# A change to a kernel

A Trainium2 kernel in raw Bass. Each change is traced through the code before it is run; then its result is given, and at the end why.

## The inputs

From the reference program:

~~~python
D_MODEL = 2048
BATCH = 1
SEQ = 512
DEPTH = 2
DEC_BATCH = 8
DEC_SEQ = 16
PAST_LEN = 128
CHUNK = 64
PLE_DIM = 256
POOL_W = 1024
POOL_WINDOWS = (2, 4, 8, 16)
POOL_GROUPS = len(POOL_WINDOWS)
POOL_GW = POOL_W // POOL_GROUPS
POOL_HIST = max(POOL_WINDOWS) - 1
RET_HEADS = 4
RET_DK = 256
RET_DV = 256
RET_W = RET_HEADS * RET_DV
MIX_W = POOL_W + RET_W
IN_W = 2 * POOL_W + 2 * RET_HEADS * RET_DK + 2 * RET_W
ROPE_BASE = 10000.0
EPS = 1e-6
GN_EPS = 1e-5
kernel_name = 'hymba_pool_retnet_streaming_step'
_drawn_inputs = setup_inputs
def setup_inputs(seed: int = 0) -> dict:
    key = jax.random.key(seed)
    ks = jax.random.split(key, 20)
    f32 = jnp.float32
    nrm = lambda k, s, sc: jax.random.normal(k, s, f32) * sc
    return {
        'x_prompt': nrm(ks[0], (BATCH, SEQ, D_MODEL), 1.0),
        'x_sample': nrm(ks[1], (DEC_BATCH, DEC_SEQ, D_MODEL), 1.0),
        'p_prompt': nrm(ks[2], (DEPTH, BATCH, SEQ, PLE_DIM), 1.0),
        'p_sample': nrm(ks[3], (DEPTH, DEC_BATCH, DEC_SEQ, PLE_DIM), 1.0),
        'state_pool': nrm(ks[4], (DEPTH, DEC_BATCH, POOL_HIST, POOL_W), 1.0),
        'state_ret': nrm(ks[5], (DEPTH, DEC_BATCH, RET_HEADS, RET_DK, RET_DV), 0.1),
        'g_mix': 1.0 + nrm(ks[6], (DEPTH, D_MODEL), 0.02),
        'w_in': nrm(ks[7], (DEPTH, D_MODEL, IN_W), D_MODEL ** -0.5),
        'w_pool': nrm(ks[8], (DEPTH, POOL_GROUPS, POOL_GW, POOL_GW), POOL_GW ** -0.5),
        'pool_scale': 1.0 + nrm(ks[9], (DEPTH, POOL_W), 0.02),
        'g_gn': 1.0 + nrm(ks[10], (DEPTH, RET_W), 0.02),
        'w_out': nrm(ks[11], (DEPTH, MIX_W, D_MODEL), MIX_W ** -0.5),
        'g_ple': 1.0 + nrm(ks[12], (DEPTH, D_MODEL), 0.02),
        'w_pg': nrm(ks[13], (DEPTH, D_MODEL, D_MODEL), D_MODEL ** -0.5),
        'w_ple': nrm(ks[14], (DEPTH, PLE_DIM, D_MODEL), PLE_DIM ** -0.5),
        'g_final': 1.0 + nrm(ks[15], (D_MODEL,), 0.02),
    }
def setup_inputs(seed=0):
    import zlib
    import numpy as np
    out = dict(_drawn_inputs(seed))
    spreads = {}
    factors = {'pool_scale': 6.807, 'g_gn': 6.091, 'g_ple': 8.0, 'g_final': 2.746}
    for name, (base, spread) in spreads.items():
        noise = np.random.default_rng([zlib.crc32(name.encode()), seed]).standard_normal(out[name].shape)
        drawn = base * np.exp(spread * noise) if base else spread * noise
        out[name] = __import__('jax').numpy.asarray(drawn.astype(out[name].dtype))
    for name, factor in factors.items():
        out[name] = (out[name] * factor).astype(out[name].dtype)
    return out
~~~

## The kernel

This version passes the check below. Parts that the changes do not touch are left out, as marked.

~~~python
from contextlib import ExitStack
import concourse.bass as bass
from concourse import mybir
F32 = mybir.dt.float32
F32R = mybir.dt.float32r
ALU = mybir.AluOpType
ACT = mybir.ActivationFunctionType
P = 128
D = 2048
DEPTH = 2
NPT = 4
NP = NPT * P
NT = NPT + 1
TOK = NT * P
SB, SL = 8, 16
HEADS = 4
# ... lines 17 to 21 left out
NW = 512
KT = D // P
PAIRS = KT // 2
EPS, GN_EPS = 1e-6, 1e-5
RET0 = HEADS * DH
G_OUT = D // NW
KINDS = ("uq", "kv", "gt") * HEADS + ("out",) * G_OUT + ("pg",) * G_OUT
G_LAYER = len(KINDS)
# ... lines 30 to 39 left out
def emptied():
    counts, out = {"A": 0, "V": 0}, {}
    for q in range(DEPTH * G_LAYER):
        for t, e in enumerate(EMPTIED_BY[KINDS[q % G_LAYER]]):
# ... lines 44 to 46 left out
def side_units():
    u = []
    for l in range(DEPTH):
        u += [("s", l, 0, j) for j in (1, 2, 3)] if l else []
        u += [("sum", 2 * l), ("row", 2 * l)]
        for h in range(HEADS):
# ... lines 53 to 62 stand in the diff
            u += [("ple", l, g, i) for i in range(NT)]
        u += [("s", l + 1, 0, 0)] if l + 1 < DEPTH else []
    u += [("sum", 2 * DEPTH), ("row", 2 * DEPTH)]
    assert len(set(u)) == len(u)
    return {key: i for i, key in enumerate(u)}
EMPTIED = emptied()
UNIT = side_units()
def ready(*key):
    return UNIT[key] + 1
def freed(*key):
    return UNIT[key] + 3
def count(q, t):
    return EMPTIED[q, t][1]
# ... lines 76 to 80 left out
C_VP = C_D2 + NT
# ... lines 82 to 84 left out
PC = (0, KT, 2 * KT)
PC_LAYER = 3 * KT
PC_FIN = DEPTH * PC_LAYER
STREAMS = (0, 4, 2, 6, 1, 5, 3, 7)
# ... lines 89 to 96 stand in the diff
        def sb(name, shape, dt=F32):
            return ctx.enter_context(nc.sbuf_tensor(name, shape, dt))
        def shared(first, second):
            with nc.sbuf_tensor(*first) as one_tensor:
# ... lines 101 to 104 left out
        def sem(name):
            return ctx.enter_context(nc.semaphore(name))
        HT = sb("HT", [P, KT, NP])
        HS = sb("HS", [P, D])
        Ahi = sb("Ahi", [P, KT, TOK], F32R)
        Alo = sb("Alo", [P, KT, TOK], F32R)
        raw = sb("raw", [P, 2, 2, NW])
        Whi = sb("Whi", [P, 2, 2, NW], F32R)
# ... lines 113 to 119 left out
        XF, X = shared(("XF", [P, 4, NW], F32), ("X", [P, 4, NW], F32R))
# ... lines 121 to 127 left out
        ident = sb("ident", [P, P])
        ones = sb("ones", [P, P])
        par = sb("par", [P, PC_FIN + KT])
        primer = sb("primer", [P, 1])
        ssq = sb("ssq", [P, G_OUT])
        ssq2 = sb("ssq2", [P, 2])
        msum = sb("msum", [P, NT])
        ms = sb("ms", [P, NT])
        rstd = sb("rstd", [P, NT])
        mhalf = sb("mhalf", [P, NT])
# ... lines 138 to 146 left out
        wide = (XF[:, 0:2], XF[:, 2:4])
        pT = XF[:].rearrange("p a n -> p (a n)")[:, 0:2 * TOK].rearrange("p (c n) -> p c n", c=2)
        wple_hi, wple_lo = X[:, 0:2], X[:, 2:4]
        kv_hi, kv_lo = stage[:, 0].bitcast(F32R), stage[:, 1].bitcast(F32R)
        wple = Ss[:, 0:2].rearrange("p a b c -> p (a b c)").rearrange("p (k n) -> p k n", k=2)
# ... lines 152 to 157 stand in the diff
            return HT[:, HEADS * 2 + 2 * h:HEADS * 2 + 2 * h + 2].rearrange("p a n -> p (a n)") \
                .rearrange("p (t c) -> p t c", t=NPT)
# ... lines 160 to 165 stand in the diff
        tables, settled, zeroed = sem("tables"), sem("settled"), sem("zeroed")
        par_in, ident_in, hs_in, rope_in, cs_in = (sem(n) for n in ("par_in", "ident_in", "hs_in", "rope_in", "cs_in"))
        x_in = [sem(f"x_in{c}") for c in range(len(X_GROUPS))]
        w_landed = [sem("w_landed0"), sem("w_landed1")]
        w_hi, w_lo, w_used = sem("w_hi"), sem("w_lo"), sem("w_used")
        acc_ready = sem("acc_ready")
        acc_out = {"A": sem("acc_out_a"), "V": sem("acc_out_v")}
        side_ready, side_free = sem("side_ready"), sem("side_free")
        a_hi, a_lo, t_high = sem("a_hi"), sem("a_lo"), sem("t_high")
        sq_done, sq_added, ssq_done = sem("sq_done"), sem("sq_added"), sem("ssq_done")
        ms_done, rstd_done, diag_done = sem("ms_done"), sem("rstd_done"), sem("diag_done")
        cs_scaled, rot_done, q_rot, pooled = sem("cs_scaled"), sem("rot_done"), sem("q_rot"), sem("pooled")
        head_in, upool_out = sem("head_in"), sem("upool_out")
        s_in = [sem(f"s_in{j}") for j in range(4)]
        s_out = [sem(f"s_out{j}") for j in range(4)]
        sp_out = sem("sp_out")
        qtm_in, vd_in = sem("qtm_in"), sem("vd_in")
        kv_split, kv_written, kv_stacked = sem("kv_split"), sem("kv_written"), sem("kv_stacked")
        os_ready, os_free = sem("os_ready"), sem("os_free")
        gn_in, gn_pow = sem("gn_in"), sem("gn_pow")
        o_norm, silu_done, mix_done, hs_mix = sem("o_norm"), sem("silu_done"), sem("mix_done"), sem("hs_mix")
        hres_out, res_in = sem("hres_out"), sem("res_in")
        p_in, p_high, p_low = sem("p_in"), sem("p_high"), sem("p_low")
        wple_in, wple_high, wple_low = sem("wple_in"), sem("wple_high"), sem("wple_low")
        sig_done, gated, h_new = sem("sig_done"), sem("gated"), sem("h_new")
# ... lines 191 to 196 stand in the diff
        w_ple_v = a["w_ple"].rearrange("l (k p) c -> l p k c", p=P)
        w_pool_v = a["w_pool"].rearrange("l g (k p) c -> l g p k c", p=P)
        st_v = a["state_ret"].rearrange("l b h (k p) c -> l b h p k c", p=P)
# ... lines 200 to 204 left out
        def settle(e):
            e.sem_inc(settled, 1)
        def load_x(e, c):
            k = slice(*X_GROUPS[c])
            e.dma_start(HT[:, k], a["x_t"][:, k, 0:NP]).then_inc(x_in[c], 16)
            e.dma_start(xs[:, k], a["x_t"][:, k, NP:TOK]).then_inc(x_in[c], 16)
        def x_group(k):
            return next(c for c, (first, end) in enumerate(X_GROUPS) if first <= k < end)
        @block.sync
        def _(sp):
            def load_pair(m):
                q, p = divmod(m, PAIRS)
                l, n = divmod(q, G_LAYER)
                k = order_of(q)[2 * p]
                for kk in range(2):
                    dst = raw[:, p % 2, kk, :]
# ... lines 221 to 223 left out
                    else:
                        g = (n - Q_OUT) % G_OUT
                        src = (w_out_v if n < Q_PG else w_pg_v)[l, :, k + kk, g * NW:(g + 1) * NW]
                    sp.dma_start(dst, src).then_inc(w_landed[p % 2], 16)
            load_pair(0)
            load_x(sp, 1)
# ... lines 230 to 246 stand in the diff
            po.dma_start(ident[:], a["c_ident"]).then_inc(ident_in, 16)
            po.memset(mhalf[:], -0.5).then_inc(zeroed, 1)
            po.memset(ones[:], 1.0).then_inc(zeroed, 1)
# ... lines 250 to 252 left out
            def rsqrt(n):
                po.wait_ge(ms_done, n)
                settle(po)
                nc.gpsimd.tensor_tensor(rstd[:], ms[:], mhalf[:], ALU.pow).then_inc(rstd_done, 1)
            for l in range(DEPTH):
                if l:
                    for c in range(G_OUT):
                        po.wait_ge(h_new, H_NEW * (l - 1) + (2 * c + 1 if c < G_OUT - 1 else H_NEW))
                        settle(po)
                        k = slice(4 * c, 4 * c + 4)
                        po.dma_start(hresT[:, k], HT[:, k]).then_inc(hres_out, 16)
                    po.dma_start(hresS, HS[:]).then_inc(hres_out, 16)
                    po.wait_ge(q_rot, HEADS * l)
# ... lines 266 to 269 left out
                for h in range(HEADS):
# ... lines 271 to 278 left out
                    po.dma_start(hist[0:SB * HIST, :], hist_v[l, :, h * DH:(h + 1) * DH]).then_inc(head_in, 16)
# ... lines 280 to 286 left out
                    def store_state(b):
                        po.wait_ge(side_free, freed("ds", l, h, b))
# ... lines 289 to 292 left out
                    po.wait_ge(acc_out["V"], count(q, 1))
                    settle(po)
                    po.dma_start(a["new_pool_prompt_t"][l, h], Z[:, 0:2, NP - HIST:NP]).then_inc(upool_out, 16)
                    po.wait_ge(acc_out["A"], count(q, NPT))
                    settle(po)
                    for b in range(SB):
                        po.dma_start(a["new_pool_sample"][l, b, :, h * DH:(h + 1) * DH],
                                     Z[b * SL + 1:(b + 1) * SL, NPT, 0:DH]).then_inc(upool_out, 16)
# ... lines 301 to 304 left out
                    po.wait_ge(side_free, freed("d", l, h, NPT - 1))
# ... lines 306 to 309 left out
                    nc.gpsimd.tensor_tensor(gp[:], gv[:], mhalf[:], ALU.pow).then_inc(gn_pow, 1)
# ... lines 311 to 315 left out
                for g in range(G_OUT):
                    if g:
                        po.wait_ge(acc_out["V"], count(l * G_LAYER + Q_OUT + g - 1, NPT))
                    else:
                        po.wait_ge(side_free, freed("ot", l, HEADS - 1, 1))
# ... lines 321 to 323 left out
                    po.dma_start(Z[:, NPT], (hresS if l else xs_v)[:, g * NW:(g + 1) * NW]).then_inc(res_in, 16)
                for j in range(2):
                    po.wait_ge(s_out[j], 32 * HEADS * (l + 1))
                settle(po)
                po.dma_start(wple, w_ple_v[l, :, :, 0:NW]).then_inc(wple_in, 16)
                rsqrt(2 * l + 2)
                for g in range(1, G_OUT):
                    po.wait_ge(wple_low, l * G_OUT + g)
                    settle(po)
                    po.dma_start(wple, w_ple_v[l, :, :, g * NW:(g + 1) * NW]).then_inc(wple_in, 16)
            for dst, cols in ((gfin_lo, slice(0, D // 2)), (gfin_hi, slice(D // 2, D))):
                po.dma_start(dst, a["g_final"][cols].partition_broadcast(P)).then_inc(gfin_in, 16)
            po.wait_ge(gfin_in, 32)
            po.wait_ge(ssq_done, 2 * DEPTH * G_OUT + 3)
            settle(po)
# ... lines 339 to 345 stand in the diff
            po.wait_ge(sp_out, DEPTH * HEADS * 16)
        @block.scalar
        def _(ac):
# ... lines 349 to 351 left out
            ac.dma_start(par[:], a["c_par"]).then_inc(par_in, 16)
# ... lines 353 to 355 left out
            def hi(m):
                if m == DEPTH * G_LAYER * PAIRS:
# ... lines 358 to 361 left out
                nc.scalar.activation(Whi[:, p % 2], raw[:, p % 2], ACT.Copy).then_inc(w_hi, 1)
            def conv_hi(c, i):
                l, part = divmod(c, 3)
                k = ORDERS[part][i]
                scale = par[:, l * PC_LAYER + PC[part] + k:][:, 0:1]
                if c == 0:
                    ac.wait_ge(x_in[x_group(k)], 32)
                    nc.scalar.activation(Ahi[:, k, NP:TOK], xs[:, k], ACT.Copy, scale=scale)
                else:
# ... lines 371 to 374 left out
                    elif part == 1 and k < 2 * HEADS:
                        ac.wait_ge(mix_done, l * 2 * HEADS + k + 1)
                    elif part == 1:
                        ac.wait_ge(side_free, freed("ot", l, k // 2 - HEADS, k % 2))
                    else:
                        ac.wait_ge(acc_out["V"], count(l * G_LAYER + Q_OUT + k // 4, k % 4))
                nc.scalar.activation(Ahi[:, k, 0:NP], HT[:, k], ACT.Copy, scale=scale).then_inc(a_hi, 1)
            def t_hi(l, part, j):
                ac.wait_ge(side_ready, ready("s", l, part, j))
                bank = side[:, UNIT["s", l, part, j] % 2]
                for i, k in enumerate(ORDERS[part][4 * j:4 * j + 4]):
                    col = l * PC_LAYER + PC[part] + k
                    last = nc.scalar.activation(Ahi[:, k, NP:TOK], bank[:, i * P:(i + 1) * P], ACT.Copy,
                                                scale=par[:, col:col + 1])
# ... lines 389 to 394 left out
            def square(nn, k):
# ... lines 396 to 398 left out
                nc.scalar.activation(stage[:, k % 2], HT[:, k], ACT.Square).then_inc(sq_done, 1)
            def square_sample(nn, g):
                ac.wait_ge(sq_added, nn * KT + 4 * g + 3)
                nc.scalar.activation(stage[:, 0], HS[:, g * NW:(g + 1) * NW], ACT.Square, accum_out=ssq[:, g:g + 1]) \
                    .then_inc(ssq_done, 1)
            def squares(nn, g, s, first):
                if s == first and g:
                    ac.wait_ge(ssq_done, nn * G_OUT + g)
# ... lines 407 to 422 left out
            for l in range(DEPTH):
# ... lines 424 to 434 left out
                def kv_and_gates(h, extra=lambda s: None):
# ... lines 436 to 458 left out
                    def decayed_chunk(c):
                        if c >= 2:
                            ac.wait_ge(side_ready, ready("d", l, h, c - 2))
                        nc.scalar.activation(vd[:, c % 2], Z[:, c, DH:NW], ACT.Copy,
                                             scale=head[:, C_VP:C_VP + 1]).then_inc(vd_in, 1)
# ... lines 464 to 480 left out
                    def stack_kv():
                        ac.wait_ge(kv_written, hh * 64 + 64)
                        for i in range(2):
                            ac.dma_start(X[i * STACK_BASE:i * STACK_BASE + STACK].bitcast(F32),
                                         kv_parts[i * (P // 2):(i + 1) * (P // 2)]
                                         .rearrange("(b j) i c -> (j i) b c", j=SL)).then_inc(kv_stacked, 16)
                    def gate_jobs(s):
                        if s == 0:
                            ac.wait_ge(head_in, hh * 48 + 48)
                            ac.wait_ge(acc_out["A"], count(q, NPT))
# ... lines 491 to 496 left out
                    for t in range(NPT):
                        ac.wait_ge(acc_out["V"], count(q + 1, t))
                        nc.scalar.activation(Z[:, t], Z[:, t], ACT.Silu).then_inc(silu_done, 1)
                    empty(q + 1, NPT, stage[:, 0], ACT.Silu, rstd[:, NPT:NT])
                def first_jobs(s):
                    if l == 0:
# ... lines 503 to 506 left out
                        if s >= 4 and s % 2 == 0 and s < 12:
                            g = (s - 4) // 2
                            ac.wait_ge(x_in[x_group(4 * g + 3)], 32)
                            if g:
                                ac.wait_ge(ssq_done, g)
# ... lines 512 to 519 left out
                    else:
                        if s < 4:
                            conv_hi(3 * l, 12 + s)
                        for j in {0: (1,), 2: (2,), 5: (3,)}.get(s, ()):
# ... lines 524 to 530 left out
                ac.wait_ge(rstd_done, 2 * l + 1)
                heads_uq(0)
                for h in range(HEADS - 1):
                    kv_and_gates(h)
                    stream(l * G_LAYER + 3 * h + 3)
                    heads_uq(h + 1)
# ... lines 537 to 551 stand in the diff
                        ac.wait_ge(os_ready, HEADS * (l + 1))
                        nc.scalar.activation(pT_hi[:], pT, ACT.Copy).then_inc(p_high, 1)
                def later_out_jobs(s, g):
                    if s == 3:
                        ac.wait_ge(acc_out["V"], count(l * G_LAYER + Q_OUT + g - 1, NPT))
                        ac.wait_ge(hs_mix, HEADS * (l + 1))
# ... lines 558 to 568 left out
                def split_wple(g):
                    ac.wait_ge(wple_in, (l * G_OUT + g + 1) * 16)
                    if g:
                        ac.wait_ge(side_ready, ready("ple", l, g - 1, NT - 1))
                    else:
                        ac.wait_ge(p_low, l + 1)
                    nc.scalar.activation(wple_hi, wple, ACT.Copy).then_inc(wple_high, 1)
                def pg_jobs(s):
                    if s < 4:
                        conv_hi(3 * l + 2, 12 + s)
                    for j in {0: (1,), 2: (2,), 5: (3,)}.get(s, ()):
                        t_hi(l, 2, j)
                    if s == 3:
                        ac.wait_ge(acc_out["V"], count(l * G_LAYER + Q_PG - 1, NPT))
# ... lines 583 to 587 left out
                def later_pg_jobs(s, g):
                    if s == 0:
                        split_wple(g)
                    if s == 4:
# ... lines 592 to 597 stand in the diff
                        if s == 13:
                            t_hi(l + 1, 0, 0)
                def gates(g):
                    q, n = l * G_LAYER + Q_PG + g, (l * G_OUT + g) * NT
                    for t in range(NPT):
                        ac.wait_ge(acc_out["V"], count(q, t))
                        nc.scalar.activation(stage[:, t % 2], stage[:, t % 2], ACT.Sigmoid).then_inc(sig_done, 1)
                    ac.wait_ge(gated, n + 3)
                    empty(q, NPT, stage[:, 0], ACT.Sigmoid, rstd[:, NPT:NT])
                stream(l * G_LAYER + Q_PG, pg_jobs)
                ac.wait_ge(rstd_done, 2 * l + 2)
# ... lines 609 to 611 left out
                    gates(g)
            for t in range(NPT):
                ac.wait_ge(h_new, H_NEW * (DEPTH - 1) + 6 + t + 1)
                nc.scalar.activation(last_sq[t], HT[:, 12 + t], ACT.Square).then_inc(sq_done, 1)
# ... lines 616 to 623 stand in the diff
            ve.sem_inc(w_lo, 2)
            ve.sem_inc(side_free, 2)
            nc.vector.memset(primer[:], 0.0).then_inc(tables, 1)
            class Chain:
# ... lines 628 to 632 left out
                def wait(self):
                    ve.wait_ge(self.s, self.n)
            pool, rot, gn, gate, mean = (Chain(s) for s in (ch_pool, ch_rot, ch_gn, ch_gate, ch_ms))
            def lo(m):
                if m == DEPTH * G_LAYER * PAIRS:
# ... lines 638 to 645 left out
            def conv_lo(c, i):
                l, part = divmod(c, 3)
                k, col = ORDERS[part][i], l * PC_LAYER + PC[part]
                ve.wait_ge(a_hi, c * KT + i + 1)
                if c == 0:
                    residue(Alo[:, k, NP:TOK], xs[:, k], k, col, Ahi[:, k, NP:TOK])
                residue(Alo[:, k, 0:NP], HT[:, k], k, col, Ahi[:, k, 0:NP]).then_inc(a_lo, 1)
            def t_lo(l, part, j):
                ve.wait_ge(t_high, (3 * l + part - 1) * 4 + j + 1)
# ... lines 655 to 658 left out
                last.then_inc(side_free, 1)
# ... lines 660 to 664 left out
            def evac(key, write):
                ve.wait_ge(side_ready, ready(*key))
                write(side[:, UNIT[key] % 2]).then_inc(side_free, 1)
# ... lines 668 to 671 left out
            def add_square(nn, k):
                j = nn * KT + k
                ve.wait_ge(sq_done, j + 1)
                if k == 0:
                    nc.vector.tensor_copy(sqacc, stage[:, 0]).then_inc(sq_added, 1)
                else:
                    ve.wait_ge(sq_added, j)
                    nc.vector.tensor_tensor(sqacc, sqacc, stage[:, k % 2], ALU.add).then_inc(sq_added, 1)
            def mean_square(nn):
                evac(("sum", nn), copy(msum[:, 0:NPT]))
                ve.wait_ge(ssq_done, nn * G_OUT + G_OUT)
                mean(nc.vector.tensor_tensor(ssq2[:], ssq[:, 0:2], ssq[:, 2:4], ALU.add))
                mean.wait()
                mean(nc.vector.tensor_tensor(msum[:, NPT:NT], ssq2[:, 0:1], ssq2[:, 1:2], ALU.add))
                mean.wait()
                ve.wait_ge(side_free, freed("sum", nn))
                nc.vector.tensor_scalar(ms[:], msum[:], 1.0 / D, EPS, ALU.mult, ALU.add).then_inc(ms_done, 1)
# ... lines 689 to 717 left out
            for l in range(DEPTH):
# ... lines 719 to 753 left out
                            nc.vector.tensor_tensor(HT[:, 2 * HEADS + 2 * h + i], side[:, UNIT["ot", l, h, i] % 2],
                                                    Z[:, 2 + i], ALU.mult).then_inc(side_free, 1)
# ... lines 756 to 759 left out
                def kv_and_gates(h, extra=lambda s: None):
# ... lines 761 to 840 left out
                        evac(("ds", l, h, b), lambda bank: nc.vector.scalar_tensor_tensor(
                            out=state, in0=state, scalar=head[:, C_GS:C_GS + 1], in1=bank,
                            op0=ALU.mult, op1=ALU.add))
# ... lines 844 to 857 left out
                    def gate_jobs(s):
# ... lines 859 to 863 left out
                        if s == 4:
# ... lines 865 to 869 left out
                            nc.vector.tensor_tensor(kv_lo[:, DH:NW], Z[:, NPT, DH:NW],
                                                    kv_hi[:, DH:NW].bitcast(F32), ALU.subtract).then_inc(kv_split, 1)
# ... lines 872 to 890 left out
                        if s == 13:
# ... lines 892 to 894 left out
                            normalize(NPT, osb).then_inc(os_free, 1)
# ... lines 896 to 906 left out
                    for i in range(2):
                        ve.wait_ge(silu_done, hh * NPT + i + 1)
                        nc.vector.tensor_tensor(HT[:, 2 * h + i], HT[:, 2 * h + i], Z[:, i], ALU.mult) \
                            .then_inc(mix_done, 1)
                    both = HS[:].rearrange("p (a b) -> p a b", a=2)[:, :, h * DH:(h + 1) * DH]
                    ve.wait_ge(acc_out["A"], count(q + 1, NPT))
                    nc.vector.tensor_tensor(both, both, stage[:, 0].rearrange("p (a b) -> p a b", a=2), ALU.mult) \
                        .then_inc(hs_mix, 1)
                for h in range(HEADS - 1):
                    kv_and_gates(h)
                    stream(l * G_LAYER + 3 * h + 3, lambda s: turned_output(h, s))
                    heads_uq(h + 1)
# ... lines 919 to 927 stand in the diff
                    q = l * G_LAYER + Q_OUT + g
                    ve.wait_ge(res_in, (l * G_OUT + g + 1) * 32)
                    for t in range(NT):
# ... lines 931 to 934 left out
                        out = HT[:, 4 * g + t] if t < NPT else HS[:, g * NW:(g + 1) * NW]
                        nc.vector.tensor_tensor(out, acc[:, t], Z[:, t], ALU.add).then_inc(acc_out["V"], 1)
                def out_jobs(s):
# ... lines 938 to 944 stand in the diff
                        nc.vector.tensor_tensor(pT_lo[:], pT, pT_hi[:].bitcast(F32), ALU.subtract).then_inc(p_low, 1)
                def later_out_jobs(s, g):
                    if g == 1 and s == 3:
                        ve.wait_ge(s_out[2], 32 * HEADS * (l + 1))
# ... lines 949 to 961 left out
                    add_residual(g)
                def ple(g, i):
                    evac(("ple", l, g, i), copy(Z[:, i]))
# ... lines 965 to 971 stand in the diff
                        if t < NPT:
                            ve.wait_ge(sig_done, n * NPT + t + 1)
                        else:
                            ve.wait_ge(acc_out["A"], count(q, NPT))
                        nc.vector.tensor_tensor(Z[:, t], stage[:, t % 2], Z[:, t], ALU.mult).then_inc(gated, 1)
                    if g:
                        ve.wait_ge(ssq_done, (2 * l + 2) * G_OUT + g)
                    else:
                        ve.wait_ge(ssq_done, (2 * l + 2) * G_OUT)
                    scaled(q, 0, stage[:, 0])
                    scaled(q, 1, stage[:, 1])
                    for t in range(2):
# ... lines 984 to 991 stand in the diff
                    nc.vector.tensor_tensor(tiles, tiles, Z[:, 0:NPT], ALU.add).then_inc(h_new, 1)
                    nc.vector.tensor_tensor(cols, cols, Z[:, NPT], ALU.add).then_inc(h_new, 1)
                def pg_jobs(s):
                    if s < 4:
                        conv_lo(3 * l + 2, 12 + s)
                    for j in {0: (1,), 2: (2,), 5: (3,)}.get(s, ()):
# ... lines 998 to 1000 left out
                    if s == 8:
                        split_wple(0)
                        mean_square(2 * l + 1)
# ... lines 1004 to 1010 left out
                def later_pg_jobs(s, g):
# ... lines 1012 to 1021 left out
                    if g == G_OUT - 1 and l + 1 < DEPTH:
                        if 2 <= s < 14:
                            conv_lo(3 * l + 3, s - 2)
                        if s == 13:
                            t_lo(l + 1, 0, 0)
                stream(l * G_LAYER + Q_PG, pg_jobs)
# ... lines 1028 to 1049 stand in the diff
            def mm(out, lhsT, rhs, start=True, stop=True):
                return nc.tensor.matmul(out, lhsT, rhs, start=start, stop=stop)
            def stream(q, jobs=lambda s: None, first_of=None):
                ks, flipped = order_of(q), KINDS[q % G_LAYER] != "kv"
                def tile(s, t):
                    k = ks[s]
                    p, kk = divmod(s, 2)
                    if s == 0 and q:
                        e, n = EMPTIED[q - 1, t]
                        pe.wait_ge(acc_out[e], n)
                    if first_of and t == 0:
                        pe.wait_ge(a_lo, (first_of[0] * 3 + first_of[1]) * KT + s + 1)
                    if first_of and first_of != (0, 0) and t == NPT and s % 4 == 0:
                        pe.wait_ge(side_free, freed("s", *first_of, s // 4))
                    hi, lo = Whi[:, p % 2, kk], Wlo[:, p % 2, kk]
                    first, last = s == 0, s == KT - 1
                    if flipped and t < NPT:
                        cols = slice(t * P, (t + 1) * P)
# ... lines 1068 to 1089 left out
                tile(KT - 2, 1)
                tile(KT - 1, 1)
                jobs(KT - 1)
                for t in range(2, NT):
                    tile(KT - 2, t)
                    tile(KT - 1, t)
            def unit(*key):
                pe.wait_ge(side_free, UNIT[key] + 1)
                return side[:, UNIT[key] % 2]
            def turn_sample(l, part, j):
                bank = unit("s", l, part, j)
                for i, k in enumerate(ORDERS[part][4 * j:4 * j + 4]):
                    last = nc.tensor.transpose(bank[:, i * P:(i + 1) * P], HS[:, k * P:(k + 1) * P], ident[:])
                last.then_inc(side_ready, 1)
            def sums(nn):
                last_norm = nn == 2 * DEPTH
# ... lines 1106 to 1119 stand in the diff
                pe.wait_ge(diag_done, nn + 1)
                mm(bank, ones[:], diag.rearrange("p t n -> p (t n)")).then_inc(side_ready, 1)
            for l in range(DEPTH):
                def first_jobs(s):
                    if l:
                        for j in {0: (1,), 2: (2,), 5: (3,)}.get(s, ()):
# ... lines 1126 to 1132 left out
                def turn_output(h, s):
                    if s == 2:
                        pe.wait_ge(o_norm, l * HEADS + h + 1)
                        oT = o_tokens(h)
                        for i in range(2):
# ... lines 1138 to 1141 left out
                            last.then_inc(side_ready, 1)
                stream(l * G_LAYER, first_jobs, first_of=(l, 0))
                def kv_and_gates(h, extra=lambda s: None):
                    hh, q = l * HEADS + h, l * G_LAYER + 3 * h + 1
                    def band():
                        bank = unit("band", l, h)
                        r = SB * HIST
                        for ch in range(2):
                            out, cols = bank[:, ch * P:(ch + 1) * P], slice(ch * P, (ch + 1) * P)
                            mm(out, Z[:, NPT, cols], head[:, C_BANDS:C_BANDS + P], stop=False)
                            last = mm(out, hist[0:r, cols], head[0:r, C_HISTS:C_HISTS + P], start=False)
                        last.then_inc(side_ready, 1)
                    def pool_map(i):
# ... lines 1155 to 1160 left out
                        last.then_inc(side_ready, 1)
                    def turn_queries():
# ... lines 1163 to 1166 left out
                        last.then_inc(side_ready, 1)
                    def kv_jobs(s):
                        if s == 3:
                            pe.wait_ge(acc_out["A"], count(q - 1, NPT))
# ... lines 1171 to 1176 left out
                        if s == 6:
                            pe.wait_ge(side_free, freed("band", l, h))
# ... lines 1179 to 1206 left out
                    def update(c):
# ... lines 1208 to 1212 left out
                        last.then_inc(side_ready, 1)
                    def stream_outputs(part):
                        for half in range(2):
                            for j in range(4):
                                b = STREAMS[part * 4 + j]
                                if half == 0:
                                    pe.wait_ge(s_in[j], hh * 32 + 16 * (part + 1))
# ... lines 1220 to 1225 left out
                    def stream_update(b):
# ... lines 1227 to 1234 left out
                        last.then_inc(side_ready, 1)
                    def gate_jobs(s):
# ... lines 1237 to 1242 left out
                        if s == 5:
                            pe.wait_ge(q_rot, hh + 1)
                            pe.wait_ge(side_free, freed("k", l, h, 1))
                            scores(0, range(NPT))
                        if s == 6:
                            pe.wait_ge(side_free, freed("k", l, h, 2))
                            scores(1, (NPT,))
                            pe.wait_ge(side_free, freed("sc", l, h, 0))
                            output(0)
                        if s == 7:
                            update(0)
                            pe.wait_ge(side_free, freed("sc", l, h, 1))
# ... lines 1255 to 1273 left out
                        for b in {13: (5,), 14: (6, 7)}.get(s, ()):
                            stream_update(b)
                        extra(s)
                    stream(q + 1, gate_jobs)
                for h in range(HEADS - 1):
# ... lines 1279 to 1285 stand in the diff
                    for j in {0: (1,), 4: (2,), 9: (3,)}.get(s, ()):
                        if j == 3:
                            pe.wait_ge(hs_mix, (l + 1) * HEADS)
                        turn_sample(l, 1, j)
                    turn_output(HEADS - 1, s)
# ... lines 1291 to 1297 left out
                def ple(g, i):
                    bank = unit("ple", l, g, i)
                    for c in range(2):
                        first, last = c == 0, c == 1
                        if i < NPT:
                            cols = slice(i * P, (i + 1) * P)
# ... lines 1304 to 1310 left out
                    done.then_inc(side_ready, 1)
                def pg_jobs(s):
                    for j in {0: (1,), 2: (2,), 5: (3,)}.get(s, ()):
                        if j == 3:
                            pe.wait_ge(acc_out["V"], count(l * G_LAYER + Q_PG - 1, NPT))
# ... lines 1316 to 1326 left out
                def later_pg_jobs(s, g):
                    if s == 3:
                        pe.wait_ge(wple_low, l * G_OUT + g + 1)
                    if s % 2 and 3 <= s <= 11:
                        ple(g, s // 2 - 1)
                    if g == G_OUT - 1 and l + 1 < DEPTH and s == 13:
# ... lines 1333 to 1342 stand in the diff
    import numpy as np
    n = np.arange(P)
    pos = np.concatenate([np.arange(NP), PAST + np.arange(P) % SL]).astype(np.float32)
# ... lines 1346 to 1348 left out
    rope = np.concatenate([np.cos(ang), np.sin(ang)], axis=1).reshape(NT, P, DH).transpose(1, 0, 2)
    cs = np.stack([np.cos(ang[0:NP]).T, np.sin(ang[0:NP]).T], axis=1)
    head = np.zeros((HEADS, P, C_HEAD))
    b, i = n // SL, n % SL
    same = b[:, None] == b[None, :]
    key_scale = DH ** -0.5
    for h in range(HEADS):
# ... lines 1356 to 1375 left out
def _layouts(inputs):
    import numpy as np
    def columns(prompt, sample):
        rows = np.concatenate([np.asarray(prompt)[..., 0, :, :],
                               np.asarray(sample).reshape(*sample.shape[:-3], SB * SL, sample.shape[-1])], axis=-2)
        parts = rows.reshape(*rows.shape[:-1], rows.shape[-1] // P, P)
        return np.moveaxis(parts, (-1, -2), (0, -2))
    def scales(*names):
        return np.concatenate([np.asarray(inputs[n]) for n in names], axis=-1).reshape(-1, KT, P)
    x_t = columns(inputs["x_prompt"], inputs["x_sample"])
    p_t = columns(inputs["p_prompt"], inputs["p_sample"])
    layers = np.stack([scales("g_mix"), scales("pool_scale", "g_gn"), scales("g_ple")], axis=1)
    par = np.concatenate([layers.reshape(DEPTH * 3 * KT, P), np.asarray(inputs["g_final"]).reshape(KT, P)], axis=0).T
    return {"x_t": x_t, "p_t": p_t, "c_par": par}
def kernel(**inputs):
    import numpy as _np
# ... lines 1392 to 1396 left out
    for name, value in [(n, inputs[n]) for n in _INS] + list(_layouts(inputs).items()) + list(_tables().items()):
        value = _np.ascontiguousarray(value)
        arrays[f"in_{name}"] = value
        a[name] = nc.dram_tensor(f"in_{name}", value.shape, _mybir.dt.from_np(value.dtype), kind="ExternalInput").ap()
    for name, shape in _OUTS:
        a[name] = nc.dram_tensor(f"out_{name}", shape, F32, kind="ExternalOutput").ap()
# ... lines 1403 to 1408 stand in the diff
~~~

## The check

Each version is built for the chip and then run in the instruction-level simulator with its race detector on. The run must end, and the outputs must be finite and agree with the reference within bounds. A version can fail by a data race, a semaphore race, a deadlock, NaN or inf, wrong values, a read of memory that it has not written, or a refusal by the build. The simulator fills memory that was never written with NaN and refuses most reads of bytes that still belong to an earlier tile. The race detector takes semaphore waits and drains, with what follows from them, as order. Queue order serves between TensorE's matmuls and transposes, except in the row-tile case below; on another engine it does not order a compute instruction's write after an earlier compute instruction's read, whatever the distance. It also counts as data races, when nothing orders them, two engines on one PSUM bank and 32-partition quadrant, reads included; two matmuls from different row tiles of one tiling mode into one bank and quadrant; and two Pool instructions in which different Q7 cores both read or both write the same 16 partitions, the cores being counted from each operand's start partition. A wait on an engine's compute instruction covers its earlier compute instructions. Most reads of SBUF or PSUM bytes last written under another tensor's name are refused, padding included.

## Change 1, to the kernel above

~~~diff
--- before.py
+++ after.py
@@ -53,10 +53,11 @@
             u += [("ot", l, h - 1, 0), ("ot", l, h - 1, 1)] if h else []
             u += [("band", l, h), ("map", l, h, 0), ("map", l, h, 1), ("map", l, h, 2), ("qs", l, h)]
             u += [("k", l, h, i) for i in range(3)] + [("sc", l, h, 0), ("sc", l, h, 1)]
-            u += [("o", l, h, 0), ("d", l, h, 0)] + [("ds", l, h, b) for b in range(4)]
+            u += [("o", l, h, 0), ("d", l, h, 0)] + ([("s", l, 1, 0)] if h == HEADS - 1 else [])
+            u += [("ds", l, h, b) for b in range(4)]
             u += [("o", l, h, 1), ("d", l, h, 1), ("o", l, h, 2), ("d", l, h, 2), ("ds", l, h, 4)]
             u += [("o", l, h, 3), ("d", l, h, 3)] + [("ds", l, h, b) for b in range(5, 8)]
-        u += [("s", l, 1, 0), ("s", l, 1, 1), ("ot", l, 3, 0), ("ot", l, 3, 1), ("s", l, 1, 2), ("s", l, 1, 3)]
+        u += [("s", l, 1, 1), ("ot", l, 3, 0), ("ot", l, 3, 1), ("s", l, 1, 2), ("s", l, 1, 3)]
         u += [("s", l, 2, j) for j in range(4)]
         u += [("sum", 2 * l + 1), ("ple", l, 0, 0), ("row", 2 * l + 1)] + [("ple", l, 0, i) for i in range(1, NT)]
         for g in range(1, G_OUT):
@@ -89,8 +90,9 @@
 BLOCK = 2 * SL
 STACK = 3 * SL
 STACK_BASE = 64
-X_GROUPS = ((0, 2), (2, 4), (4, 8), (8, 12), (12, 16))
+X_GROUPS = ((0, 1), (1, 2), (2, 4), (4, 8), (8, 12), (12, 16))
 H_NEW = 2 * (G_OUT - 1) + NT
+KTOK = 8
 UPOOL = 16 * (SB + 1)
 def build(nc, a):
     with ExitStack() as ctx:
@@ -152,6 +154,8 @@
         sqacc = Ss[:, 2].rearrange("p b c -> p (b c)")
         xs = Z[:, 0:NPT].rearrange("p t n -> p (t n)").rearrange("p (k n) -> p k n", k=KT)
         last_sq = (qT[:, 0, 0:NP], qT[:, 1, 0:NP], kT[:, 0, 0:NP], kT[:, 1, 0:NP])
+        y_tok = [m[:].rearrange(s).rearrange("p (t n) -> p t n", t=2)
+                 for m, s in ((raw, "p a b n -> p (a b n)"), (XF, "p a n -> p (a n)"))]
         gfin_lo = cs[:].rearrange("p a n -> p (a n)")
         gfin_hi = rope[:].rearrange("p t n -> p (t n)")[:, 0:D // 2]
         def o_tokens(h):
@@ -160,6 +164,8 @@
         acc = psum("acc", [P, NT, NW])
         side = psum("side", [P, 2, NW])
         osb = psum("osb", [P, NW])
+        def turned_bank(i):
+            return (osb[:], *(acc[:, t] for t in range(NT)))[i % 6]
         kv_parts = nc.dram_tensor("kv_parts", [P, 3, NW], F32, kind="Internal").ap()
         hresT = nc.dram_tensor("h_residual_t", [P, KT, NP], F32, kind="Internal").ap()
         hresS = nc.dram_tensor("h_residual_s", [P, D], F32, kind="Internal").ap()
@@ -191,6 +197,7 @@
         ch_pool, ch_rot, ch_gn, ch_gate, ch_ms = (sem(n) for n in ("ch_pool", "ch_rot", "ch_gn", "ch_gate", "ch_ms"))
         gfin_in, gmul_done = sem("gfin_in"), sem("gmul_done")
         y_done, ys_first, ys_last, y_out = sem("y_done"), sem("ys_first"), sem("ys_last"), sem("y_out")
+        g_done, yt_ready, yt_done = sem("g_done"), sem("yt_ready"), sem("yt_done")
         w_in_v = a["w_in"].rearrange("l (k p) (s c) -> l p k s c", p=P, s=6)
         w_out_v = a["w_out"].rearrange("l (k p) c -> l p k c", p=P)
         w_pg_v = a["w_pg"].rearrange("l (k p) c -> l p k c", p=P)
@@ -230,17 +237,21 @@
             for m in range(1, DEPTH * G_LAYER * PAIRS):
                 sp.wait_ge(w_lo, m + 1)
                 load_pair(m)
-            for k in range(0, KT, 2):
-                sp.wait_ge(y_done, k + 2)
-                sp.dma_start(a["y_prompt_t"][:, k:k + 2], HT[:, k:k + 2]).then_inc(y_out, 16)
+            for i in range(NPT):
+                for k in (KTOK + 2 * i, KTOK + 2 * i + 1):
+                    sp.wait_ge(y_done, k - KTOK + 1)
+                    sp.dma_start(a["y_prompt_t"][:, k - KTOK], HT[:, k]).then_inc(y_out, 16)
+                sp.wait_ge(yt_done, 2 * i + 2)
+                sp.dma_start(a["y_prompt"][i * P:(i + 1) * P, :], y_tok[i // 2][:, i % 2]).then_inc(y_out, 16)
             ys = a["y_sample"].rearrange("b s n -> (b s) n")
             sp.wait_ge(ys_first, 1)
             sp.dma_start(ys[:, 0:D - NW], HS[:, 0:D - NW]).then_inc(y_out, 16)
             sp.wait_ge(ys_last, 1)
             sp.dma_start(ys[:, D - NW:D], HS[:, D - NW:D]).then_inc(y_out, 16)
-            sp.wait_ge(y_out, 16 * (KT // 2 + 2))
+            sp.wait_ge(y_out, 16 * (KT - KTOK + NPT + 2))
         @block.gpsimd
         def _(po):
+            po.wait_ge(x_in[0], 32)
             for c in range(2, len(X_GROUPS)):
                 load_x(po, c)
             po.dma_start(HS[:], xs_v).then_inc(hs_in, 16)
@@ -339,7 +350,10 @@
             nc.gpsimd.tensor_tensor(HS[:, 0:D // 2], HS[:, 0:D // 2], gfin_lo, ALU.mult).then_inc(gmul_done, 1)
             nc.gpsimd.tensor_tensor(HS[:, D // 2:D - NW], HS[:, D // 2:D - NW], gfin_hi[:, 0:D // 2 - NW], ALU.mult) \
                 .then_inc(gmul_done, 1)
-            rsqrt(2 * DEPTH + 1)
+            for i, cols in enumerate((slice(0, NPT), slice(NPT, NT))):
+                po.wait_ge(ms_done, 2 * DEPTH + i + 1)
+                settle(po)
+                nc.gpsimd.tensor_tensor(rstd[:, cols], ms[:, cols], mhalf[:, cols], ALU.pow).then_inc(rstd_done, 1)
             po.wait_ge(upool_out, DEPTH * HEADS * UPOOL)
             for j in range(4):
                 po.wait_ge(s_out[j], DEPTH * HEADS * 32)
@@ -537,15 +551,15 @@
                 def last_gate_jobs(s):
                     if 2 <= s < 8:
                         conv_hi(3 * l + 1, s - 2)
-                    if 10 <= s:
+                    if 10 <= s < 14:
                         conv_hi(3 * l + 1, s - 4)
-                    if s == 15:
+                    if s == 7:
                         t_hi(l, 1, 0)
                 kv_and_gates(HEADS - 1, last_gate_jobs)
                 def out_jobs(s):
                     for j in {0: (1,), 4: (2,), 9: (3,)}.get(s, ()):
                         t_hi(l, 1, j)
-                    for i in {3: (12,), 5: (13,), 7: (14,), 8: (15,)}.get(s, ()):
+                    for i in {1: (10,), 2: (11,), 3: (12,), 5: (13,), 7: (14,), 8: (15,)}.get(s, ()):
                         conv_hi(3 * l + 1, i)
                     if s == 12:
                         ac.wait_ge(p_in, 16 * (l + 1))
@@ -592,6 +606,11 @@
                         ac.wait_ge(h_new, H_NEW * l + 2 * g)
                         ac.wait_ge(gated, (l * G_OUT + g) * NT)
                     squares(2 * l + 2, g - 1, s, 4)
+                    if g == G_OUT - 1 and l + 1 == DEPTH and s >= 9:
+                        for k in {9: (0,), 10: (1,), 11: (2,), 12: (3,), 13: (4,), 14: (5,), 15: (6, 7)}[s]:
+                            ac.wait_ge(sq_done, 2 * DEPTH * KT + 12)
+                            nc.scalar.activation(HT[:, k], HT[:, k], ACT.Copy,
+                                                 scale=par[:, PC_FIN + k:PC_FIN + k + 1]).then_inc(g_done, 1)
                     if g == G_OUT - 1 and l + 1 < DEPTH:
                         if 2 <= s < 14:
                             conv_hi(3 * l + 3, s - 2)
@@ -616,8 +635,14 @@
             ac.wait_ge(h_new, H_NEW * DEPTH)
             nc.scalar.activation(vd[:].rearrange("p a b -> p (a b)"), HS[:, D - NW:D], ACT.Square,
                                  accum_out=ssq[:, 3:4]).then_inc(ssq_done, 1)
+            ac.wait_ge(rstd_done, 2 * DEPTH + 1)
+            for i in range(2 * NPT):
+                t, part = divmod(i, 2)
+                ac.wait_ge(yt_ready, i + 1)
+                nc.scalar.activation(y_tok[t // 2][:, t % 2, part * NW:(part + 1) * NW], turned_bank(i), ACT.Copy,
+                                     scale=rstd[:, t:t + 1]).then_inc(yt_done, 1)
             ac.wait_ge(gmul_done, 2)
-            ac.wait_ge(rstd_done, 2 * DEPTH + 1)
+            ac.wait_ge(rstd_done, 2 * DEPTH + 2)
             nc.scalar.activation(HS[:, 0:D - NW], HS[:, 0:D - NW], ACT.Copy, scale=rstd[:, NPT:NT]).then_inc(ys_first, 1)
         @block.vector
         def _(ve):
@@ -919,9 +944,9 @@
                 def last_gate_jobs(s):
                     if 2 <= s < 8:
                         conv_lo(3 * l + 1, s - 2)
-                    if 10 <= s:
+                    if 10 <= s < 14:
                         conv_lo(3 * l + 1, s - 4)
-                    if s == 15:
+                    if s == 7:
                         t_lo(l, 1, 0)
                 kv_and_gates(HEADS - 1, last_gate_jobs)
                 def add_residual(g):
@@ -938,7 +963,7 @@
                     for j in {0: (1,), 4: (2,), 9: (3,)}.get(s, ()):
                         t_lo(l, 1, j)
                     turned_output(HEADS - 1, s)
-                    for i in {3: (12,), 5: (13,), 7: (14,), 8: (15,)}.get(s, ()):
+                    for i in {1: (10,), 2: (11,), 3: (12,), 5: (13,), 7: (14,), 8: (15,)}.get(s, ()):
                         conv_lo(3 * l + 1, i)
                     if s == 12:
                         ve.wait_ge(p_high, l + 1)
@@ -965,7 +990,7 @@
                 def split_wple(g):
                     ve.wait_ge(wple_high, l * G_OUT + g + 1)
                     nc.vector.tensor_tensor(wple_lo, wple, wple_hi.bitcast(F32), ALU.subtract).then_inc(wple_low, 1)
-                def gate_ple(g):
+                def gate_ple(g, then=lambda t: None):
                     q, n = l * G_LAYER + Q_PG + g, l * G_OUT + g
                     ve.wait_ge(side_free, freed("ple", l, g, NT - 1))
                     def gated_tile(t):
@@ -984,8 +1009,10 @@
                         gated_tile(t)
                         ve.wait_ge(gated, n * NT + t + 1)
                         scaled(q, t + 2, stage[:, t])
+                        then(t)
                     for t in (2, 3, 4):
                         gated_tile(t)
+                        then(t)
                 def add_ple(g):
                     ve.wait_ge(gated, (l * G_OUT + g + 1) * NT)
                     tiles, cols = HT[:, 4 * g:4 * g + 4], HS[:, g * NW:(g + 1) * NW]
@@ -1028,22 +1055,33 @@
                 gate_ple(0)
                 for g in range(1, G_OUT):
                     stream(l * G_LAYER + Q_PG + g, lambda s: later_pg_jobs(s, g))
-                    gate_ple(g)
-                for t in range(NT):
+                    if g < G_OUT - 1:
+                        gate_ple(g)
+                def add_tile(t):
                     ve.wait_ge(gated, ((l + 1) * G_OUT - 1) * NT + t + 1)
                     out = HT[:, 12 + t] if t < NPT else HS[:, D - NW:D]
                     nc.vector.tensor_tensor(out, out, Z[:, t], ALU.add).then_inc(h_new, 1)
-            mean_square(2 * DEPTH)
+                gate_ple(G_OUT - 1, add_tile)
+            evac(("sum", 2 * DEPTH), lambda bank: nc.vector.tensor_scalar(
+                ms[:, 0:NPT], bank[:, 0:NPT], 1.0 / D, EPS, ALU.mult, ALU.add))
+            ve.sem_inc(ms_done, 1)
+            ve.wait_ge(ssq_done, 2 * DEPTH * G_OUT + G_OUT)
+            mean(nc.vector.tensor_tensor(ssq2[:], ssq[:, 0:2], ssq[:, 2:4], ALU.add))
+            mean.wait()
+            mean(nc.vector.tensor_tensor(msum[:, NPT:NT], ssq2[:, 0:1], ssq2[:, 1:2], ALU.add))
+            mean.wait()
+            nc.vector.tensor_scalar(ms[:, NPT:NT], msum[:, NPT:NT], 1.0 / D, EPS, ALU.mult, ALU.add).then_inc(ms_done, 1)
             diagonals(2 * DEPTH)
+            ve.wait_ge(side_ready, ready("row", 2 * DEPTH))
+            for k in range(KTOK, KT):
+                nc.vector.scalar_tensor_tensor(out=HT[:, k], in0=HT[:, k], scalar=par[:, PC_FIN + k:PC_FIN + k + 1],
+                                               in1=side[:, UNIT["row", 2 * DEPTH] % 2], op0=ALU.mult, op1=ALU.mult) \
+                    .then_inc(y_done, 1)
             ve.wait_ge(gfin_in, 32)
+            ve.wait_ge(rstd_done, 2 * DEPTH + 2)
             nc.vector.scalar_tensor_tensor(out=HS[:, D - NW:D], in0=HS[:, D - NW:D], scalar=rstd[:, NPT:NT],
                                            in1=gfin_hi[:, D // 2 - NW:D // 2], op0=ALU.mult, op1=ALU.mult) \
                 .then_inc(ys_last, 1)
-            ve.wait_ge(side_ready, ready("row", 2 * DEPTH))
-            for k in range(KT):
-                nc.vector.scalar_tensor_tensor(out=HT[:, k], in0=HT[:, k], scalar=par[:, PC_FIN + k:PC_FIN + k + 1],
-                                               in1=side[:, UNIT["row", 2 * DEPTH] % 2], op0=ALU.mult, op1=ALU.mult) \
-                    .then_inc(y_done, 1)
         @block.tensor
         def _(pe):
             pe.sem_inc(w_used, 2)
@@ -1106,14 +1144,14 @@
                 pe.wait_ge(sq_added, nn * KT + (12 if last_norm else KT))
                 if nn == 0:
                     pe.wait_ge(zeroed, 3)
-                if last_norm:
-                    pe.wait_ge(sq_done, nn * KT + KT)
                 bank = unit("sum", nn)
                 parts = (sqacc, *last_sq) if last_norm else (sqacc,)
-                for t in range(NPT):
-                    for i, part in enumerate(parts):
-                        last = mm(bank[:, t:t + 1], part[:, t * P:(t + 1) * P], ones[:, 0:1],
-                                  i == 0, i == len(parts) - 1)
+                for i, part in enumerate(parts):
+                    if i:
+                        pe.wait_ge(sq_done, nn * KT + 12 + i)
+                    for t in range(NPT):
+                        last = nc.tensor.matmul(bank[:, t:t + 1], part[:, t * P:(t + 1) * P], ones[:, 0:1],
+                                                start=(i == 0), stop=(i == len(parts) - 1), skip_group_check=True)
                 last.then_inc(side_ready, 1)
             def rows(nn):
                 bank = unit("row", nn)
@@ -1279,7 +1317,7 @@
                     kv_and_gates(h)
                     stream(l * G_LAYER + 3 * h + 3, lambda s: turn_output(h, s))
                 def last_gate_jobs(s):
-                    if s == 15:
+                    if s == 7:
                         turn_sample(l, 1, 0)
                 kv_and_gates(HEADS - 1, last_gate_jobs)
                 def out_jobs(s):
@@ -1333,10 +1371,30 @@
                         turn_sample(l + 1, 0, 0)
                 for g in range(1, G_OUT):
                     stream(l * G_LAYER + Q_PG + g, lambda s: later_pg_jobs(s, g))
+            def turn_back(i):
+                t, part = divmod(i, 2)
+                bank = turned_bank(i)
+                if i == 0:
+                    pe.wait_ge(g_done, KTOK)
+                elif i < 6:
+                    e, n = EMPTIED[DEPTH * G_LAYER - 1, i - 1]
+                    pe.wait_ge(acc_out[e], n)
+                else:
+                    pe.wait_ge(yt_done, i - 5)
+                for k in range(4):
+                    last = nc.tensor.transpose(bank[:, k * P:(k + 1) * P], HT[:, 4 * part + k, t * P:(t + 1) * P],
+                                               ident[:])
+                last.then_inc(yt_ready, 1)
+            for i in range(3):
+                turn_back(i)
             sums(2 * DEPTH)
+            for i in range(3, 5):
+                turn_back(i)
             rows(2 * DEPTH)
+            for i in range(5, 2 * NPT):
+                turn_back(i)
 _INS = ["x_sample", "state_pool", "state_ret", "w_in", "w_pool", "w_out", "w_pg", "w_ple", "g_final"]
-_OUTS = [("y_prompt_t", (P, KT, NP)), ("y_sample", (SB, SL, D)),
+_OUTS = [("y_prompt", (NP, KTOK * P)), ("y_prompt_t", (P, KT - KTOK, NP)), ("y_sample", (SB, SL, D)),
          ("new_pool_prompt_t", (DEPTH, HEADS, P, 2, HIST)), ("new_ret_prompt", (DEPTH, 1, HEADS, DH, DH)),
          ("new_pool_sample", (DEPTH, SB, HIST, HEADS * DH)), ("new_ret_sample", (DEPTH, SB, HEADS, DH, DH))]
 def _tables():
@@ -1403,6 +1461,7 @@
     build(nc, a)
     r = _run(nc, [arrays], core_ids=[0])
     out = {name: r.results[0][f"out_{name}"] for name, _ in _OUTS}
-    out["y_prompt_t"] = out["y_prompt_t"].transpose(2, 1, 0).reshape(1, NP, D)
+    turned = out.pop("y_prompt_t").transpose(2, 1, 0).reshape(NP, D - KTOK * P)
+    out["y_prompt"] = _np.concatenate([out["y_prompt"], turned], axis=1).reshape(1, NP, D)
     out["new_pool_prompt_t"] = out["new_pool_prompt_t"].transpose(0, 4, 1, 3, 2).reshape(DEPTH, 1, HIST, HEADS * DH)
-    return tuple(out[name] for name, _ in _OUTS)
+    return tuple(out[name] for name, _ in _OUTS if name in out)
~~~

### Trace

1. The hunks, in order.
- `side_units`: `("s", l, 1, 0)` moves to just after `("d", l, 3, 0)`; `UNIT` indices and `side` parity shift.
- `X_GROUPS` grows to six groups; `KTOK = 8`.
- `y_tok`: views of `raw` and `XF`, each [128, 2, 1024].
- `turned_bank`: `osb` and the five `acc` banks.
- New semaphores `g_done`, `yt_ready`, `yt_done`.
- Sync: new stores, new `y_out` total.
- Pool: waits on `x_in[0]`; the last `rsqrt` is split in two.
- ScalarE: `t_hi(l, 1, 0)` at `s == 7`, conversions 10 and 11 moved, `HT[:, 0:8]` scaled in place, turned banks copied to `y_tok`.
- VectorE: the same moves, `add_tile` inside `gate_ple`, `mean_square(4)` replaced, `ve.sem_inc(ms_done, 1)`.
- TensorE: `sums` loops swapped, `turn_sample` at `s == 7`, `turn_back`.
- Host: new outputs and concatenation.

2. The moved unit. TensorE issues `output(0)` at `s == 6` and `update(0)` at `s == 7`; `extra(s)` comes last. The new order needs `stream_update(0)` after `s == 7`, and the lines placing it, on TensorE and VectorE, are left out. Does `t_hi` overwrite `Ahi[:, k, NP:TOK]` under a running matmul? It waits on `ready("s", l, 1, 0)`, raised by a TensorE instruction issued after the early steps of the stream, and such a wait covers the earlier ones. `ORDERS` is left out.

3. Conversion indices. `s = 2..7` gives 0..5, `s = 10..13` gives 6..9, and `out_jobs` gives 10..15 at `s = 1, 2, 3, 5, 7, 8`. That is sixteen, ascending, on both engines, so `a_hi` and `a_lo` count as before. TensorE needs index 10 at its step 10, well after it is issued.

4. `X_GROUPS`. Sync loads group 1, Pool loads groups 2 to 5, and `x_group(k)` follows the tuple. The load of group 0 is in lines left out; the printed lines show no cycle through `x_in[0]`.

5. In-place scaling of `HT[:, 0:8]`. The last writers are `add_ple(0)` and `add_ple(1)`. `ac.wait_ge(h_new, H_NEW * l + 2 * g)` is 11 + 6 = 17 at `l = 1, g = 3`, which covers both. ScalarE's own earlier squares are covered by `sq_done >= 64 + 12 = 76`. The step at which square 11 is issued is left out. `g_done` ends at 6 + 2 = 8, equal to `KTOK`.

6. `add_tile`. Its wait is `((l + 1) * 4 - 1) * 5 + t + 1`, which is 36..40 for `l = 1`; `gated_tile(t)` with `n = 7` raises `gated` to exactly those values just before. `h_new` still rises in order t = 0..4, to 18..22, matching ScalarE's waits `11 + 6 + t + 1` and 22.

7. `turn_back`. Trip 0 writes `osb` after `g_done >= 8`, which covers every transpose read of `HT[:, 0:8]`. Trip 1 writes `acc[:, 0]` after `EMPTIED[last, 0]`; trip 5 writes `acc[:, 4]` after `EMPTIED[last, 4]`. Trip 6 reuses `osb` after `yt_done >= 1`, trip 7 reuses `acc[:, 0]` after `yt_done >= 2`. Four fp32 transposes fill 512 columns, one bank, and accumulate nothing. Is there a cycle? `sums` needs no `yt_done`, and ScalarE's copies 0 and 1 need only `rstd_done >= 5` and trips already issued, so none forms.

8. `y_tok`. ScalarE writes [t // 2][t % 2], halves 0 and 1, under the names `raw` and `XF`, and the store of tile i waits on `yt_done >= 2i + 2`. Every byte read was written under that name. TensorE's last reads of `X` precede `yt_ready`. The waits inside `lo` and TensorE's `stream` that cover the last reads of `raw` are left out. `y_out` receives 8 + 4 + 2 = 14 stores, 224, as waited.

9. `sums` for `nn < 4`. `parts` has one member; each matmul has `start` and `stop`, overwrites its column, and nothing accumulates. The result is unchanged.

10. `sums(4)`. `parts` has five members and `start=(i == 0)` is set on all four matmuls of the first trip, all in one bank. The Trainium skill, "PSUM — Partial Sum Buffer", states that a first matmul clears the written-bits of the whole bank on the quadrants written, and that a later matmul overwrites where the bit is clear. After `i = 0, t = 3` only column 3 has its bit. At `i = 1` columns 0, 1, 2 are overwritten, so `sqacc`, twelve of sixteen feature tiles, is lost there. The mean square is near a quarter, `rstd[:, 0:3]` about twice too large, and tokens 0..383 of `y_prompt` come out finite and wrong. `skip_group_check=True` names a check to be skipped.

11. The first half of the last norm. `evac(("sum", 4), ...)` issues the `tensor_scalar` that writes `ms[:, 0:NPT]`, with its completion increment on `side_free`. The next line is `ve.sem_inc(ms_done, 1)`, taking `ms_done` from 4 to 5. Pool runs `po.wait_ge(ms_done, 2 * DEPTH + 0 + 1)`, which is 5, then `settle(po)`, then the `pow` reading `ms[:, 0:4]`. Does 5 mean the write has completed? The same skill page states that an increment on a sequencer-only instruction can fire once earlier instructions are dispatched, and is no completion signal. The removed `mean_square` attached `.then_inc(ms_done, 1)` to the writer itself, and waited on `freed("sum", nn)`; both are gone. Pool's other waits, `gfin_in >= 32` and `ssq_done >= 19`, are met by events before the write, and `settle` is only an increment. Nothing orders VectorE's write of `ms[:, 0:4]` before Pool's read.

12. Is `ms_done` also ambiguous? The increment to 6 sits on a `tensor_scalar` issued after the `sem_inc` and behind two `mean.wait()` lines, so 5 is always reached by the `sem_inc`. Pool's second read, `ms[:, 4:5]`, waits on the writer's own increment and is ordered.

13. The remaining `rstd` uses. Pool's write of `rstd[:, 4:5]` follows `ms_done >= 6`, which follows `ssq_done >= 20`, raised by ScalarE after its sigmoid read of that column. The readers on both engines wait on `rstd_done >= 6`. `diagonals` is left out. VectorE's writes of `HT[:, 8:16]` follow `ready("row", 4)`, after `sums` waited on `sq_done >= 80`.

14. Weighing. Two faults follow from printed lines. The lost partial sum of step 10 is certain but finite, and shows only when outputs are compared after the run. The missing order of step 11 is present on every schedule and is met during the run, at Pool's `pow` on `ms[:, 0:4]`. The forecast is a data race on `ms`; should the bare increment be counted as covering the write, wrong values would follow instead.

Verdict before the run: it fails with a data race (chance of passing: 2 in 100).

### Result

The version failed with a data race.

~~~text
RaceCondition: Single-core race (core 0)
READ(ms) without proper synchronization with prior op WRITE(ms) which is DVE instruction #1552, but this READ is only synchronized with DVE instructions through #1550.
Prior Instruction I-7124 : DVE TensorScalarPtr wait:S[side_ready]>=293 out=[dt.float32@ms_set:[[5, 128], [1, 4]]] in=[dt.float32@side_set:[[1024, 128], [1, 4]], 0.00048828125, 0.000001] op0=AluOpType.mult reverse0=False op1=AluOpType.add reverse1=False apply_transpose=False is_tensor_scalar_addr=False is_scalar_tensor_tensor=False is_tensor_tensor_scan=False negate_second_output=False  update:S[side_free]++1
Current Instruction I-1736 :  PL TensorTensor out=[dt.float32@rstd_set:[[5, 128], [1, 4]]] in=[dt.float32@ms_set:[[5, 128], [1, 4]], dt.float32@mhalf_set:[[5, 128], [1, 4]]] op=AluOpType.pow  update:S[rstd_done]++1
~~~

## Trying a fix

Step 11 found it: DVE #1552 writes ms, I-1736 reads it, covered only through #1550. VectorE must wait for that write's side_free increment before raising ms_done; this keeps Pool's early start. Step 10's written-bits fault is mended too, with one start per bank.

~~~diff
--- before.py
+++ after.py
@@ -1065,4 +1065,5 @@
             evac(("sum", 2 * DEPTH), lambda bank: nc.vector.tensor_scalar(
                 ms[:, 0:NPT], bank[:, 0:NPT], 1.0 / D, EPS, ALU.mult, ALU.add))
+            ve.wait_ge(side_free, freed("sum", 2 * DEPTH))
             ve.sem_inc(ms_done, 1)
             ve.wait_ge(ssq_done, 2 * DEPTH * G_OUT + G_OUT)
@@ -1152,5 +1153,5 @@
                     for t in range(NPT):
                         last = nc.tensor.matmul(bank[:, t:t + 1], part[:, t * P:(t + 1) * P], ones[:, 0:1],
-                                                start=(i == 0), stop=(i == len(parts) - 1), skip_group_check=True)
+                                                start=(i == 0 and t == 0), stop=(i == len(parts) - 1), skip_group_check=True)
                 last.then_inc(side_ready, 1)
             def rows(nn):
~~~

The added wait asks for exactly the count that the evacuation's own increment reaches, so ms_done at 5 now follows the completed write and no cycle forms. In sums, the first matmul clears the bank's bits; the other three columns are overwritten once, then all four accumulate. The removed mean_square held the same wait. What remains is a fault hidden behind the race, in the left-out diagonals or in the late stores. Chance of passing: 85 in 100.

The patched version passed the check.

The patched version passes: the race is gone and the outputs agree with the reference; it was not run on a chip. It cures the fault. VectorE gives up issuing its next instructions before that write completes; a Pool wait on `freed("sum", 2 * DEPTH)` would leave VectorE free. The change of `start` in `sums` was not run alone, so it is not proven separately.

## Why change 1 failed

The Trainium skill, "PSUM — Partial Sum Buffer", gives both rules. An increment on a sequencer-only instruction can fire once earlier instructions are dispatched, so it does not signal their completion. Before the change, `mean_square` put `.then_inc(ms_done, 1)` on the writer of `ms`. By that page a chip is exposed too: Pool could read the previous norm's `ms` (not run).

A matmul that starts a group clears the written-bits of the whole bank on its quadrants. Before the change each column finished its sum before the next column's start.

The trace in hindsight. Step 11 decided it, and its reading holds. The result settles step 14's doubt: the bare increment is not counted as covering the write. Step 10's lost partial sum was not confirmed by a comparison of outputs, since the race ended the failing run first; the patched version mends both places and passes, which agrees with step 10 without testing it alone. Steps 2, 4, 5, 8 and 13 rested partly on left-out lines (`ORDERS`, the load of group 0, the step of square 11, the last reads of `raw`, `diagonals`). The patched version leaves those places unchanged and passes, so the check raises nothing there.

To carry over. When a change signals a result with a bare `sem_inc` after the producing instruction, check which instruction carries the increment that the consumer waits on. The write is marked as complete by an increment attached to the writer, to a later compute instruction of that engine (not a sequencer-only one) or to a drain. A bare `sem_inc` serves where its own engine has first waited on such an increment or on something that follows from it; the check also takes a drain as order.
